# A change to a kernel

A Trainium2 kernel in raw Bass. Each change is traced through the code before it is run; then its result is given, and at the end why.

## The inputs

From the reference program:

~~~python
D_MODEL = 1024
BATCH = 1
SEQ = 256
DEPTH = 2
CHUNK = 64
QBLOCK = 128
HG_HEADS = 4
HG_DK = 128
HG_DV = 128
HG_WIDTH = HG_HEADS * HG_DK
SA_HEADS = 8
SA_DH = 64
SA_WIDTH = SA_HEADS * SA_DH
SA_LATENT = 128
IDX_HEADS = 4
IDX_DIM = 64
TOPK_MAX = 256
SB_HEADS = 8
SB_DH = 64
SB_WIDTH = SB_HEADS * SB_DH
N_BRANCH = 3
BRANCH_WIDTH = 512
D_FF = 2816
N_EXPERTS = 8
TOP_K_EXPERTS = 2
D_FF_EXPERT = 2816
N_DENSE = (DEPTH + 1) // 2
N_MOE = DEPTH // 2
PLE_DIM = 256
EPS = 1e-6
IN_SPLITS = (HG_WIDTH, HG_WIDTH, HG_HEADS * HG_DV, HG_HEADS * HG_DV,
             SA_WIDTH, SA_LATENT, IDX_HEADS * IDX_DIM, IDX_DIM, IDX_HEADS,
             SB_WIDTH, SB_WIDTH, SB_WIDTH, N_BRANCH * D_MODEL)
IN_WIDTH = sum(IN_SPLITS)
kernel_name = "hybrid_hgrn2_dsa_stickbreak_moe_block"
F32 = jnp.float32
_drawn_inputs = setup_inputs
def setup_inputs(seed: int = 0) -> dict:
    key = jax.random.key(seed)
    ks = jax.random.split(key, 24)
    D = D_MODEL
    def nrm(k, shape, fan_in):
        return jax.random.normal(k, shape, F32) * (fan_in ** -0.5)
    def gain(k, shape):
        return 1.0 + 0.02 * jax.random.normal(k, shape, F32)
    return {
        "x": jax.random.normal(ks[0], (BATCH, SEQ, D), F32),
        "p": jax.random.normal(ks[1], (DEPTH, BATCH, SEQ, PLE_DIM), F32),
        "lb_param": 0.1 * jax.random.normal(ks[2], (DEPTH, HG_WIDTH), F32),
        "norm_mix": gain(ks[3], (DEPTH, D)),
        "w_in": nrm(ks[4], (DEPTH, D, IN_WIDTH), D),
        "hg_onorm": gain(ks[5], (DEPTH, HG_DV)),
        "sa_cnorm": gain(ks[6], (DEPTH, SA_LATENT)),
        "sa_wk": nrm(ks[7], (DEPTH, SA_LATENT, SA_DH), SA_LATENT),
        "sa_wv": nrm(ks[8], (DEPTH, SA_LATENT, SA_DH), SA_LATENT),
        "w_branch": nrm(ks[9], (DEPTH, N_BRANCH, BRANCH_WIDTH, D), BRANCH_WIDTH),
        "w_out": nrm(ks[10], (DEPTH, D, D), D),
        "norm_ffn": gain(ks[11], (DEPTH, D)),
        "dense_wg": nrm(ks[12], (N_DENSE, D, D_FF), D),
        "dense_wu": nrm(ks[13], (N_DENSE, D, D_FF), D),
        "dense_wd": nrm(ks[14], (N_DENSE, D_FF, D), D_FF),
        "moe_router": nrm(ks[15], (N_MOE, D, N_EXPERTS), D),
        "moe_wg": nrm(ks[16], (N_MOE, N_EXPERTS, D, D_FF_EXPERT), D),
        "moe_wu": nrm(ks[17], (N_MOE, N_EXPERTS, D, D_FF_EXPERT), D),
        "moe_wd": nrm(ks[18], (N_MOE, N_EXPERTS, D_FF_EXPERT, D), D_FF_EXPERT),
        "norm_ple": gain(ks[19], (DEPTH, D)),
        "ple_gate": nrm(ks[20], (DEPTH, D, D), D),
        "ple_proj": nrm(ks[21], (DEPTH, PLE_DIM, D), PLE_DIM),
        "norm_final": gain(ks[22], (D,)),
    }
def setup_inputs(seed=0):
    import zlib
    import numpy as np
    out = dict(_drawn_inputs(seed))
    spreads = {}
    factors = {'lb_param': 5.36,
     'hg_onorm': 3.237,
     'sa_cnorm': 3.633,
     'norm_ple': 6.096,
     'norm_final': 2.832}
    for name, (base, spread) in spreads.items():
        noise = np.random.default_rng([zlib.crc32(name.encode()), seed]).standard_normal(out[name].shape)
        drawn = base * np.exp(spread * noise) if base else spread * noise
        out[name] = __import__('jax').numpy.asarray(drawn.astype(out[name].dtype))
    for name, factor in factors.items():
        out[name] = (out[name] * factor).astype(out[name].dtype)
    return out
~~~

## The kernel

This version passes the check below. Parts that the changes do not touch are left out, as marked.

~~~python
import concourse.bass as bass
from concourse import mybir
from contextlib import ExitStack
P = 128
SEQ, D = 256, 1024
DEPTH = 2
NT = SEQ // P
KC = D // P
WIDTH = 512
HG_H, SA_H, SB_H, DH, IDX_H = 4, 8, 8, 64, 4
TOPK = 64
FF = 2816
FS = 256
NS = FF // FS
NE = 8
# ... lines 16 to 43 left out
def build(nc, x, p, lb_param, norm_mix, w_in, hg_onorm, sa_cnorm, sa_wk, sa_wv, w_branch, w_out,
          norm_ffn, dense_wg, dense_wu, dense_wd, moe_router, moe_wg, moe_wu, moe_wd, norm_ple,
          ple_gate, ple_proj, norm_final, out):
    f32, f32r, i32, u32, u8 = (mybir.dt.float32, mybir.dt.float32r, mybir.dt.int32, mybir.dt.uint32,
                               mybir.dt.uint8)
    ALU, ACT, AX = mybir.AluOpType, mybir.ActivationFunctionType, mybir.AxisListType
    ctx = ExitStack()
    with ctx:
        def sb(name, cols, dt=f32):
            return ctx.enter_context(nc.sbuf_tensor(name, [P, cols], dt))
        def sem(name):
            return ctx.enter_context(nc.semaphore(name))
        h = sb("h", NT * D)
        whi, wlo = sb("whi", WR * GRAN, f32r), sb("wlo", WR * GRAN, f32r)
        ahi, alo = sb("ahi", 5120, f32r), sb("alo", 5120, f32r)
        ARENA = RAW * GRAN + 18688
        arena = sb("arena", ARENA)
        ident, later, ones = sb("ident", P), sb("later", P), sb("ones", P)
        cnorm, wk2, wv2 = sb("cnorm", P), sb("wk2", P), sb("wv2", P)
        slots_iota = sb("slots_iota", P)
        masks = sb("masks", 8 * P, u8)
        router = sb("router", KC * NE)
        lbp = sb("lbp", 2 * HG_H)
        lb, oml = sb("lb", 2 * HG_H), sb("oml", 2 * HG_H)
        lbt = sb("lbt", 4 * HG_H)
        neg_half = sb("neg_half", 8)
        small = sb("small", 111)
        gains = sb("gains", 6 * KC + DEPTH)
        psel = ahi[:, 4608:4864]
# ... lines 73 to 78 stand in the diff
            return ps[:, b * 512 + off:b * 512 + off + n]
        def raw(slot):
            return arena[:, slot * GRAN:(slot + 1) * GRAN]
        WORK = RAW * GRAN
        ZHG = WORK + 6144
        T = ZHG + 4096
        def wk(off, n):
            return arena[:, off:off + n]
        def zs(i, t, n=512):
            base = WORK + (2 * i + t) * 512 if i < 5 else ZHG + (2 * (i - 5) + t) * 512
            if i >= 9:
                base = WORK + (2 * (i - 9) + t) * 512
            return arena[:, base:base + n]
        def gate(i):
            return arena[:, WORK + 1024 * i:WORK + 1024 * i + 1024]
        gain_row = wk(ZHG, D)
        gain_rows = wk(ZHG, P)
        squares_out = wk(T + 5120, NT * D)
        def u_nat(t):
            return wk(ZHG + 1024 + t * D, D)
# ... lines 99 to 140 left out
        v_nat, v_stored, slots_done, slots_ready = (sem("v_natural"), sem("v_stored"), sem("slots_done"),
                                                    sem("slots_ready"))
# ... lines 143 to 145 left out
                                                      sem("total_done"))
        last_combined, out_scaled = sem("last_combined"), [sem("out_scaled0"), sem("out_scaled1")]
        onehot, ct_done, ct_out = sem("onehot"), sem("combT_done"), sem("combT_out")
# ... lines 149 to 155 stand in the diff
        o_tokens, o_up, o_silu, o_ff, o_tr = (sem("over_tokens"), sem("over_up"), sem("over_silu"), sem("over_ff"),
                                              sem("over_ffT_psum"))
        over_pos = sem("over_pos")
# ... lines 159 to 185 left out
        for j in range(1, NS):
            ORDER += [("up", j, 0), ("up", j, 1), ("down", j - 1, 0)]
        ORDER += [("down", NS - 1, 0)]
        def ff_granule(k, part, wg, wu, down):
            kind, j, q = ORDER[k]
            if kind == "down":
                return wide(down(j))
            return [(part(a, j, q).rearrange("(c p) f -> p c f", p=P), "gu", i) for i, a in enumerate((wg, wu))]
# ... lines 194 to 218 left out
        def h_ready(layer, stage, half):
            return 6 * layer + 2 * ("out", "ffn", "ple").index(stage) + half + 1
        QT, KT, K0, K1, BETA, SCAN = T, T + 1024, T + 2048, T + 3072, T + 4096, T + 7168
        SQT, IQT, IKT, CT, KT2, VD = T, WORK, WORK + 512, T + 1792, T + 2048, T + 2304
        PB, PT0, PT1 = T + 4096, T + 7168, (T, T + 2944)
        ISC, RELU = (WORK + 5120, WORK + 5248), (WORK + 5504, WORK + 1024)
        HQ, HK, HF, HS, HACC, HCROSS, HSG, HGS = (T, T + 1024, T + 2048, T + 3072, T + 4096, T + 5120, T + 5632,
                                                  T + 6656)
        HX = (ZHG, ZHG + 1024)
        PNAT = T + 7936
        SA_PARTS = [(8, 128, 0, 0), (4, 256, 1024, 8), (4, 256, 2048, 12)]
        DSIL, DFF = T, T + 512
# ... lines 231 to 238 left out
        LOGITS, COMB, SEL, POS = T, T + 32, T + 64, T + 96
        TOP, GAP = T + 128, T + 160
        VO, FFTO = T + 3072, T + 4096
        SIL, FFN_, CPN, CSB, Y = T + 256, T + 512, T + 768, T + 1024, T + 1536
# ... lines 243 to 248 stand in the diff
            return ap.rearrange("p (b two m) -> p b two m", two=2, m=m)
        def width_of(n):
# ... lines 251 to 280 left out
        def _(sp):
            def split(n):
                sp.wait_ge(lo_ready, 2 * (n + 1))
            for n in range(M0):
                if n < 2:
                    for t in range(NT):
                        o = t * D + 512 * n
# ... lines 288 to 305 left out
            for m in range(N_MOE):
# ... lines 307 to 310 left out
                def down(j):
# ... lines 312 to 337 left out
        def _(pool):
            count = [0]
            def link(ins):
                count[0] += 1
                ins.then_inc(pool_chain, 1)
                pool.wait_ge(pool_chain, count[0])
# ... lines 344 to 347 left out
            pool.affine_select(out=ident[:, :], in_=ident[:, :], compare_op=ALU.not_equal, fill=1.0,
                               base=0, pattern=[[-1, P]], channel_multiplier=1).then_inc(pool_consts, 1)
            pool.affine_select(out=later[:, :], in_=later[:, :], compare_op=ALU.is_ge, fill=1.0,
                               base=0, pattern=[[-1, P]], channel_multiplier=1).then_inc(pool_consts, 1)
            pool.iota(slots_iota[:, :], [[1, P]], base=0, channel_multiplier=0,
                      allow_small_or_imprecise_dtypes=True).then_inc(pool_consts, 1)
            pool.iota(token_ids[:, :], [[P, NT]], base=0, channel_multiplier=1,
                      allow_small_or_imprecise_dtypes=True).then_inc(token_ids_ready, 1)
            def build_masks():
                pool.wait_ge(pool_consts, 4)
                mf = wk(T, 8 * P)
                link(pool.memset(mf, 0.0))
                link(pool.tensor_copy(mf[:, 0:P], ident[:, :]))
                for i in range(7):
# ... lines 362 to 364 left out
                    link(pool.affine_select(out=v, in_=v, compare_op=ALU.is_ge, fill=0.0, base=0,
                                            pattern=[[-2 * m, P // (2 * m)], [0, m]], channel_multiplier=1))
                    link(pool.affine_select(out=v, in_=v, compare_op=ALU.is_ge, fill=0.0, base=m - 1,
                                            pattern=[[2 * m, P // (2 * m)], [0, m]], channel_multiplier=-1))
                pool.tensor_copy(masks[:, :], mf).then_inc(pool_consts, 1)
            def inverse_root(src, dst, n, over, ready, value, done):
                pool.wait_ge(ready, value)
                link(pool.tensor_scalar(src, src, 1.0 / over, EPS, ALU.mult, ALU.add))
                pool.tensor_tensor(dst, src, neg_half[:, 0:n], ALU.pow).then_inc(done, 1)
            def norm(r):
                inverse_root(ss, rstd(r), 2, D, squares, 2 * (r + 1), rstd_ready)
            def gather_rows():
# ... lines 377 to 380 left out
                for e in range(1, NE):
                    pool.wait_ge(slots_ready, e)
                    pool.wait_ge(gathered, 2 * e)
# ... lines 384 to 389 stand in the diff
                inverse_root(ss, rstd(3 * DEPTH), 2, D, squares, 2 * 3 * DEPTH + 4, rstd_ready)
            def sb_mask(layer, part):
                keep, beta = wk(K0 if part != 1 else K1, 1024), wk(BETA + 1024 * part, 1024)
                for k, (a, fill) in enumerate(((keep, 1.0), (beta, 0.0))):
# ... lines 394 to 396 left out
                    pool.affine_select(out=v, in_=v, compare_op=ALU.is_gt, fill=fill, base=0,
# ... lines 398 to 418 left out
        def _(act):
            def copy(dst, src):
                return nc.scalar.activation(dst, src, ACT.Copy)
            def split_hi(ring, src, w):
                for o, v in zip(halves(whi, ring, w), halves(src, 0, w)):
                    copy(o, v).then_inc(hi_ready, 1)
# ... lines 425 to 444 left out
            def hi_of_transposes(kind, half, r=None):
                for b in range(2):
# ... lines 447 to 449 left out
                    if r is None:
                        copy(ahi[:, o:o + 512], src).then_inc(at_hi, 2)
# ... lines 452 to 473 left out
            def mixer(layer, i):
                if i <= 21 and i != 13 or i >= 31:
                    act.wait_ge(pe_step, layer * N_STEPS + i + 1)
                if i == 0:
                    act.wait_ge(pool_consts, 5)
                    copy(wk(QT, 1024), bank(4, 1024)).then_inc(act_step, 1)
# ... lines 480 to 483 left out
                elif i in (4, 6, 8):
# ... lines 485 to 487 left out
                    copy(wk(dst, 1024), bank(first, 1024)).then_inc(act_step, 1)
                elif i == 5:
                    copy(wk(IQT, 512), bank(4))
                    copy(wk(IKT, 256), bank(5, 256)).then_inc(act_step, 1)
# ... lines 492 to 501 left out
                elif i == 10:
                    copy(ahi[:, 2048:3072], bank(4, 1024)).then_inc(act_step, 1)
                elif i == 11:
                    copy(wk(SQT, 1024), bank(6, 1024)).then_inc(act_step, 1)
                elif i == 12:
                    copy(wk(KT2, 512), bank(6)).then_inc(act_step, 1)
                elif i == 14:
                    exps(layer, 0)
                elif i in (16, 17, 18):
                    copy(wk((PT0, PT1[0], PT1[1])[i - 16], 1024), bank((4, 6, 4)[i - 16], 1024)).then_inc(act_step, 1)
# ... lines 512 to 517 left out
                elif i == 21:
                    nc.scalar.activation(wk(HF, 1024), bank(4, 1024), ACT.Sigmoid).then_inc(hg_sig, 1)
                    nc.scalar.activation(wk(HK, 1024), bank(4, 1024), ACT.Sigmoid, scale=-1.0).then_inc(hg_sig, 1)
                    copy(wk(HQ, 1024), bank(6, 1024)).then_inc(act_step, 1)
# ... lines 522 to 534 left out
            for layer in range(DEPTH):
                base = layer * L1
# ... lines 537 to 548 left out
                for g in range(G_OUT):
                    if g in SLICE_DONE:
                        s = SLICE_DONE[g]
                        act.wait_ge(gemm_done, base + g + 1)
# ... lines 553 to 594 left out
                def hi_of_p():
                    act.wait_ge(pt_ready, layer + 1)
                    copy(ahi[:, PT[layer]:PT[layer] + 512], bank(6 - layer)).then_inc(pt_hi, 1)
# ... lines 598 to 619 left out
                if layer == 0:
                    for k, (kind, j, q) in enumerate(ORDER):
                        if kind == "up" and q == 1:
                            act.wait_ge(gemm_done, base + G_FF + k + 1)
# ... lines 624 to 631 left out
                        if i is not None:
                            act.wait_ge(d_tr, i + 1)
                            o = 2048 + 512 * (i % 2)
                            copy(ahi[:, o:o + 512], bank(turned_bank(i))).then_inc(d_thi, 1)
                        convert(base + G_FF + k + WR)
                else:
                    act.wait_ge(rstd_ready, 5)
                    act.wait_ge(hg_natural, 2)
                    act.wait_ge(gemm_done, base + G_FF)
                    for t in range(NT):
                        nc.scalar.activation(ahi[:, t * D:(t + 1) * D], u_nat(t), ACT.Copy, scale=rstd(4, t)).then_inc(v_hi, 1)
                    act.wait_ge(gap, 1)
                    for i, sign in enumerate((-1.0, 1.0)):
# ... lines 645 to 647 left out
                    convert(base + G_OUT + 3 + WR)
                    def xg_hi_of(q, half, value):
                        act.wait_ge(gathered, value)
                        copy(ahi[:, XG + q * 1024 + half * 512:XG + q * 1024 + half * 512 + 512],
                             bank(6 + half)).then_inc(xg_hi, 1)
                    def comb_out(q, value):
                        act.wait_ge(ct_done, value)
# ... lines 655 to 661 stand in the diff
                            n, s = M0 + e * PER_E + k, e * NS + j
                            if kind == "up" and part == 0 and j > 0:
                                act.wait_ge(m_tr, s)
# ... lines 665 to 670 left out
                                act.wait_ge(gemm_done, n + 1)
                                nc.scalar.activation(wk(SIL, FS), bank(s % 2, FS), ACT.Silu).then_inc(m_silu, 1)
                            if k == PER_E - 2:
# ... lines 674 to 692 stand in the diff
                    with overflow(act):
                        with act.Fori(0, NE * NS) as u:
                            act.wait_ge(o_up, u + 1)
                            nc.scalar.activation(wk(SIL, FS), bank(0, FS), ACT.Silu).then_inc(o_silu, 1)
                first = base + G_PLE0 if layer == 0 else M0 + N_MOE
# ... lines 698 to 711 left out
                else:
                    for half in range(2):
                        if half == 1:
                            gate_of(layer, 1)
                        for t in range(NT):
                            act.wait_ge(h_last, 2 * half + t + 1)
                            nc.scalar.activation(squares_out[:, (2 * half + t) * 512:(2 * half + t + 1) * 512],
                                                 h[:, t * D + half * 512:t * D + half * 512 + 512], ACT.Square,
# ... lines 720 to 724 left out
        def _(dve):
            V = nc.vector
            count = [0]
            def link(ins):
                count[0] += 1
                ins.then_inc(dve_chain, 1)
                dve.wait_ge(dve_chain, count[0])
# ... lines 732 to 757 left out
            def sb_scan(layer, part):
# ... lines 759 to 770 left out
                V.tensor_tensor(b, b, scan[:, :, 1:n + 1], ALU.mult).then_inc(dve_step, 1)
# ... lines 772 to 813 left out
            def hg_build(level):
# ... lines 815 to 817 left out
                V.tensor_tensor(xs[:, :, 1, :], q[:, :, 1, :], f[:, :, 1, :], ALU.mult).then_inc(hg_x, 1)
            def mixer(layer, i):
# ... lines 820 to 894 left out
                elif i < 30:
# ... lines 896 to 911 left out
                    if level == 0:
                        dve.wait_ge(hg_gsig, layer + 1)
                        V.tensor_tensor(wk(ZHG + 3072, 1024), wk(ZHG + 3072, 1024), wk(HGS, 1024), ALU.mult).then_inc(hg_gs, 1)
# ... lines 915 to 917 left out
                elif i == 31:
                    dve.wait_ge(act_step, upto(ACT_STEPS, layer, 31))
                    V.reduce_sum(hss, wk(HSG, 1024).rearrange("p (a v) -> p a v", v=P), AX.X).then_inc(hg_ss, 1)
# ... lines 921 to 924 left out
                    V.tensor_tensor(o, o, hrstd.unsqueeze(2).broadcast_to([P, 8, P]), ALU.mult).then_inc(dve_step, 1)
                elif i == 32:
                    dve.wait_ge(act_step, upto(ACT_STEPS, layer, 32))
                    V.scalar_tensor_tensor(out=alo[:, 4096:5120], in0=bank(4, 1024), scalar=onorm(layer),
                                           in1=ahi[:, 4096:5120].bitcast(f32), op0=ALU.mult, op1=ALU.subtract).then_inc(dve_step, 1)
# ... lines 930 to 934 left out
            def lower_bounds():
# ... lines 936 to 948 left out
                V.tensor_scalar(oml[:, :], lb[:, :], -1.0, 1.0, ALU.mult, ALU.add).then_inc(lb_done, 1)
            for layer in range(DEPTH):
                base = layer * L1
# ... lines 952 to 963 left out
                for g in range(G_OUT):
                    if g in SLICE_DONE and SLICE_DONE[g] < 9 and SLICE_DONE[g] != 5:
                        s = SLICE_DONE[g]
                        dve.wait_ge(gemm_done, base + g + 1)
                        if s == 0:
                            dve.wait_ge(rstd_ready, 3 * layer + 1)
                        V.tensor_scalar(zs(s, 1, SLICES[s][1]), bank(2 * (s % 2) + 1, SLICES[s][1]), rstd(3 * layer, 1), None,
                                        ALU.mult).then_inc(acc_out_dve, 1)
                    if g >= G_BR:
# ... lines 973 to 976 left out
                        dve.wait_ge(gemm_done, base + g + 1)
# ... lines 978 to 981 left out
                        if bi > 0:
                            dve.wait_ge(acc_out_dve, upto(DVE_OUT, layer, A_BR + g - G_BR))
                            m = zs(9 + half, 0, 1024)
                            add = V.tensor_tensor(m, m, gt, ALU.add)
                            if bi == 2:
                                add.then_inc(merged_ready, 1)
# ... lines 988 to 998 left out
                def add_out(half):
                    dve.wait_ge(gemm_done, base + G_OUT + 2 * half + 2)
# ... lines 1001 to 1008 left out
                def times_gain(half):
                    dve.wait_ge(gain_row_landed, 16)
                    dve.wait_ge(h_half, h_ready(1, "out", half))
                    V.tensor_tensor(wk(ZHG + 1024, 2 * D).rearrange("p (t f) -> p t f", t=NT)[:, :, half * 512:half * 512 + 512],
                                    h_half_of(half), gain_row[:, half * 512:half * 512 + 512].unsqueeze(1)
                                    .broadcast_to([P, NT, 512]), ALU.mult).then_inc(hg_natural, 1)
# ... lines 1015 to 1027 left out
                if layer == 0:
# ... lines 1029 to 1032 left out
                    for k, (kind, j, q) in enumerate(ORDER):
                        if kind == "up" and q == 1:
                            for t in range(NT):
                                dve.wait_ge(d_silu, 2 * j + t + 1)
                                V.scalar_tensor_tensor(out=wk(DFF + t * FS, FS), in0=bank(up_bank(j) + t, FS, FS), scalar=rstd(1, t),
                                                       in1=wk(DSIL + t * FS, FS), op0=ALU.mult, op1=ALU.mult).then_inc(d_ff, 1)
# ... lines 1039 to 1041 left out
                        if kind == "down" and j == NS - 1:
                            for half in range(2):
                                if half == 0:
                                    dve.wait_ge(down_half, 1)
                                else:
                                    dve.wait_ge(gemm_done, base + G_PLE0)
# ... lines 1048 to 1050 left out
                else:
# ... lines 1052 to 1060 left out
                    for t in range(NT):
                        link(V.max(wk(TOP + 8 * t, 8), wk(LOGITS + 8 * t, 8)))
                        last = V.max_index(wk(TOP + 16 + 8 * t, 8).bitcast(u32), wk(TOP + 8 * t, 8), wk(LOGITS + 8 * t, 8))
                    link(last)
                    def by_tile(off, n, k):
                        return wk(off, NT * k).rearrange("p (t k) -> p t k", k=k)[:, :, 0:n]
                    V.tensor_tensor(by_tile(GAP, 1, 1), by_tile(TOP, 2, 8)[:, :, 1:2], by_tile(TOP, 2, 8)[:, :, 0:1], ALU.subtract)                        .then_inc(gap, 1)
                    link(V.tensor_copy(by_tile(GAP + 4, 2, 2),
                                       wk(TOP + 16, 16).bitcast(u32).rearrange("p (t k) -> p t k", k=8)[:, :, 0:2]))
                    one, two = by_tile(GAP + 16, 8, 8), by_tile(GAP + 32, 8, 8)
                    for i, o in enumerate((one, two)):
                        last = V.tensor_tensor(o, slots_iota[:, 0:NE].unsqueeze(1).broadcast_to([P, NT, NE]),
                                               by_tile(GAP + 4, 2, 2)[:, :, i:i + 1].broadcast_to([P, NT, NE]), ALU.is_equal)
                    link(last)
                    V.tensor_tensor(by_tile(SEL, 8, 16), one, two, ALU.add).then_inc(sel_ready, 1)
                    dve.wait_ge(gap_exp, 1)
                    for i, o in enumerate((one, two)):
                        w = by_tile(GAP + 10 + 2 * i, 1, 1).broadcast_to([P, NT, NE])
                        last = V.tensor_tensor(o, o, w, ALU.mult)
                    link(last)
                    link(V.tensor_tensor(by_tile(COMB, 8, 16), one, two, ALU.add))
                    for t in range(NT):
                        dve.wait_ge(v_hi, t + 1)
                        V.scalar_tensor_tensor(out=alo[:, t * D:(t + 1) * D], in0=u_nat(t), scalar=rstd(4, t),
                                               in1=ahi[:, t * D:(t + 1) * D].bitcast(f32), op0=ALU.mult, op1=ALU.subtract)                            .then_inc(v_lo, 1)
                    dve.wait_ge(pos_done, 1)
                    link(V.tensor_copy(by_tile(POS, 8, 16), bank(1, 16).rearrange("p (t k) -> p t k", k=8)))
                    def place_tokens(e, done, weighted=False):
                        for t in range(NT):
                            V.tensor_scalar(psel[:, t * P:(t + 1) * P], slots_iota[:, :], col(POS + 16 * t, e),
                                            col(SEL + 16 * t, e), ALU.is_equal, ALU.mult).then_inc(done, 1)
                        for t in range(NT if weighted else 0):
                            V.tensor_scalar(wk(CPN + t * P, P), slots_iota[:, :], col(POS + 16 * t, e),
                                            col(COMB + 16 * t, e), ALU.is_equal, ALU.mult).then_inc(done, 1)
                    def col(first, e):
                        return arena[:, bass.ds(e + first, 1)] if not isinstance(e, int) else wk(first + e, 1)
                    def xg_lo_of(q, half, value):
                        dve.wait_ge(xg_hi, value)
                        o = slice(XG + q * 1024 + half * 512, XG + q * 1024 + half * 512 + 512)
                        lo_of(alo[:, o], bank(6 + half), ahi[:, o]).then_inc(xg_lo, 1)
                    def ffT_lo(s, value):
# ... lines 1102 to 1110 stand in the diff
                    def y_lo(ready, o, n):
                        dve.wait_ge(m_y, ready)
                        lo_of(y_lo_[:, o:o + n], bank(2 + o // 512, n), y_hi[:, o:o + n]).then_inc(m_ylo, 1)
                    place_tokens(0, onehot)
                    convert(base + G_OUT + 3 + WR)
# ... lines 1116 to 1118 left out
                    link(V.reduce_max(wk(GAP + 48, 1), bank(4, 8), AX.X))
                    V.tensor_copy(biggest[:, :], wk(GAP + 48, 1)).then_inc(pos_ready, 1)
                    for e in range(NE):
                        q = e % 2
                        for k, (kind, j, part) in enumerate(ORDER):
# ... lines 1124 to 1131 stand in the diff
                            if k == PER_E - 1 and e == NE - 1:
                                for half in range(2):
                                    y_lo(NE + half, 512 * half, 512)
                            convert(n + WR, (lambda: ffT_lo(s, s + 1)) if k == PER_E - 3 else None)
# ... lines 1136 to 1148 stand in the diff
                                xg_lo_of(1 - q, j - 8, 2 * e + j - 8 + 3)
                    for half in range(2):
                        dve.wait_ge(last_combined, half + 1)
                        for t in range(NT):
# ... lines 1153 to 1159 stand in the diff
                        last.then_inc(over_pos, 1)
                        dve.wait_ge(over_pos, 1)
                        with dve.Fori(0, NE) as e:
                            place_tokens(e, o_onehot, weighted=True)
                            V.memset(wk(Y, 1024), 0.0)
# ... lines 1165 to 1168 left out
                            with dve.Fori(0, NS) as j:
                                dve.wait_ge(o_silu, e * NS + j + 1)
                                V.tensor_tensor(wk(FFN_, FS), wk(SIL, FS), bank(0, FS, FS), ALU.mult).then_inc(o_ff, 1)
# ... lines 1172 to 1174 left out
                                V.tensor_tensor(wk(Y, 1024), wk(Y, 1024), bank(2, 1024), ALU.add).then_inc(o_y, 1)
                                dve.wait_ge(o_y, e * NS + j + 1)
                            for t in range(NT):
                                dve.wait_ge(o_combined, e * 2 + t + 1)
                                add_to_h(h[:, t * D:(t + 1) * D], bank(6, 1024)).then_inc(o_added, 1)
                            dve.wait_ge(o_added, e * 2 + 2)
                    V.memset(wk(GAP, 1), 0.0).then_inc(h_half, 2)
                first = base + G_PLE0 if layer == 0 else M0 + N_MOE
# ... lines 1183 to 1187 left out
                def gated(half, t=None):
# ... lines 1189 to 1191 left out
                    link(V.tensor_tensor(wk(T + o, n), wk(T + o, n), bank(PROJ[half] + (t or 0), n), ALU.mult))
                    if t is None:
                        return add_to_h(h_half_of(half), wk(T + o, n).rearrange("p (t f) -> p t f", t=NT))
                    return add_to_h(h[:, t * D + half * 512:t * D + half * 512 + 512], wk(T + o, n))
# ... lines 1196 to 1202 left out
                else:
                    convert(first + 2 + WR)
                    for half in range(2):
# ... lines 1206 to 1209 left out
                        for t in range(NT):
                            o = slice(half * 512, half * 512 + 512)
                            V.tensor_tensor(u_nat(t)[:, o], h[:, t * D + half * 512:t * D + half * 512 + 512], gain_row[:, o],
                                            ALU.mult).then_inc(u_ready, 1)
                    dve.wait_ge(u_ready, 4)
            dve.wait_ge(rstd_ready, 3 * DEPTH + 1)
            V.tensor_scalar(u_nat(0), u_nat(0), rstd(3 * DEPTH, 0), None, ALU.mult).then_inc(out_scaled[0], 1)
        @block.tensor
        def _(pe):
# ... lines 1219 to 1303 left out
            def mixer(layer, i):
# ... lines 1305 to 1343 left out
                elif i == 10:
# ... lines 1345 to 1347 left out
                    for pair in range(SB_H // 2):
                        two = []
# ... lines 1350 to 1457 left out
            for layer in range(DEPTH):
                base = layer * L1
# ... lines 1460 to 1544 left out
                else:
# ... lines 1546 to 1569 left out
                    def gather(half, ready, onehot_value, done):
                        pe.wait_ge(ready, onehot_value)
                        for c in range(4):
                            for t in range(NT):
                                o = bank(6 + half, P, c * P)
                                vc = t * D + (4 * half + c) * P
# ... lines 1576 to 1578 left out
                    def tokens_of_slots():
# ... lines 1580 to 1582 left out
                        last.then_inc(slots_done, 1)
                    def turn_rows(half):
                        for c in range(4):
                            last = TE.transpose(bank(6 + half, P, c * P), wk(XN + (4 * half + c) * P, P), ident[:, :])
                        last.then_inc(gathered, 1)
                    pe.wait_ge(token_ids_ready, 1)
                    def comb_transposed(done=ct_done, begun=None):
                        for t in range(NT):
                            src = psel[:, t * P:(t + 1) * P].bitcast(f32) if begun is None else wk(CPN + t * P, P)
                            last = TE.transpose(bank(5, P, t * P), src, ident[:, :])
                            if t == 0 and begun is not None:
                                last.then_inc(begun, 1)
                        last.then_inc(done, 1)
                    def combine_half(q, t, half, o):
# ... lines 1597 to 1606 stand in the diff
                                             start=True, stop=True)
                        last.then_inc(done, 1)
                    def transpose_ff(s):
                        for c in range(2):
                            last = TE.transpose(bank(4, P, c * P), wk(FFN_ + c * P, P), ident[:, :])
                        last.then_inc(m_tr, 1)
# ... lines 1613 to 1619 stand in the diff
                            n, s = M0 + e * PER_E + k, e * NS + j
                            if kind == "up":
                                if k < 2:
                                    pe.wait_ge(xg_hi, 2 * e + k + 1)
                                    pe.wait_ge(xg_lo, 2 * e + k + 1)
# ... lines 1625 to 1633 left out
                                pe.wait_ge(m_ff, s + 2)
                                transpose_ff(s + 1)
                            pe.wait_ge(m_thi, s + 1)
# ... lines 1637 to 1643 stand in the diff
                                        .then_inc(done, 1)
# ... lines 1645 to 1676 stand in the diff
                    with overflow(pe):
                        with pe.Fori(0, NE) as e:
                            pe.wait_ge(o_onehot, e * 4 + 4)
                            comb_transposed(o_ct, o_used)
# ... lines 1681 to 1687 left out
                            with pe.Fori(0, NS) as j:
# ... lines 1689 to 1707 left out
                                for half in range(2):
                                    for c in range(2):
                                        last = TE.matmul(bank(2 + half), wk(FFTO + c * P, P),
                                                         over[:, c * D + half * 512:c * D + half * 512 + 512],
# ... lines 1712 to 1752 left out
~~~

## The check

Each version is built for the chip and then run in the instruction-level simulator with its race detector on. The run must end, and the outputs must be finite and agree with the reference within bounds. A version can fail by a data race, a semaphore race, a deadlock, NaN or inf, wrong values, a read of memory that it has not written, or a refusal by the build. The simulator fills memory that was never written with NaN and refuses most reads of bytes that still belong to an earlier tile.

## Change 1, to the kernel above

~~~diff
--- before.py
+++ after.py
@@ -73,6 +73,8 @@
         biggest = sb("biggest", 1, i32)
         token_of = sb("token_of_slot", NE, u32)
         token_ids = sb("token_ids", NT)
+        row_of = sb("row_of_token", 2 * NT, u32)
+        y_dram = nc.dram_tensor("y_rows", ((NE - 1) * P, D), f32).ap()
         v_dram = nc.dram_tensor("v_rows", (SEQ, D), f32).ap()
         ps = ctx.enter_context(nc.psum_tensor("ps", [P, 8 * 512], f32))
         def bank(b, n=512, off=0):
@@ -149,7 +151,9 @@
         gathered, xg_hi, xg_lo = sem("gathered"), sem("xg_hi"), sem("xg_lo")
         m_silu, m_ff, m_tr, m_thi, m_tlo = (sem("moe_silu"), sem("moe_ff"), sem("moe_ffT"),
                                             sem("moe_ffT_hi"), sem("moe_ffT_lo"))
-        m_y, m_ylo, combined, comb_added = sem("moe_y"), sem("moe_y_lo"), sem("combined"), sem("comb_added")
+        m_y, m_ylo, comb_added = sem("moe_y"), sem("moe_y_lo"), sem("comb_added")
+        y_stored, rows_ready, rows_added = sem("y_stored"), sem("rows_ready"), sem("rows_added")
+        rows_landed = [sem("rows_landed0"), sem("rows_landed1")]
         stored = sem("stored")
         o_landed, o_used, o_onehot, o_gathered, o_ct = (sem("over_landed"), sem("over_used"), sem("over_onehot"),
                                                         sem("over_gathered"), sem("over_combT"))
@@ -243,6 +247,8 @@
         y_hi, y_lo_, place_t = ahi[:, 0:D], alo[:, 0:D], ahi[:, D:D + 512]
         VT = T + 3072
         XN = T + 4096
+        ROWS = (XN, T + 3072)
+        KEPT, BASE, PICK, SHARE = T + 128, T + 144, T, T + 224
         XG, FFT = 2048, 4096
         PT = (4096, XG)
         def blocks(ap, m):
@@ -384,6 +390,17 @@
                     pool.indirect_dma_start(out=wk(XN, D), out_offset=None, in_=v_dram[:, :],
                                             in_offset=bass.IndirectOffsetOnAxis(ap=token_of[:, e:e + 1], axis=0))\
                         .then_inc(tokens_landed, 16)
+                    pool.wait_ge(m_y, e)
+                    pool.dma_start(y_dram[(e - 1) * P:e * P, :], wk(Y, D)).then_inc(y_stored, 16)
+                pool.wait_ge(y_stored, 16 * (NE - 1))
+                pool.wait_ge(rows_ready, 1)
+                pool.wait_ge(gathered, 2 * NE)
+                for i in range(2 * NT):
+                    if i >= 2:
+                        pool.wait_ge(rows_added, i - 1)
+                    pool.indirect_dma_start(out=wk(ROWS[i % 2], D), out_offset=None, in_=y_dram[:, :],
+                                            in_offset=bass.IndirectOffsetOnAxis(ap=row_of[:, i:i + 1], axis=0))\
+                        .then_inc(rows_landed[i % 2], 16)
             def last_norm():
                 pool.wait_ge(squares, 2 * 3 * DEPTH + 4)
                 link(pool.tensor_tensor(ss, last_ss[:, 0:2], last_ss[:, 2:4], ALU.add))
@@ -655,7 +672,6 @@
                         copy(place_t[:, q * 256:q * 256 + 256], bank(5, 256)).then_inc(ct_out, 1)
                     for half in range(2):
                         xg_hi_of(0, half, half + 1)
-                    comb_out(0, 1)
                     for e in range(NE):
                         q = e % 2
                         for k, (kind, j, part) in enumerate(ORDER):
@@ -674,19 +690,20 @@
                                 act.wait_ge(m_tr, s + 2)
                                 ffT_hi(s + 1)
                             if k == PER_E - 1:
-                                act.wait_ge(combined, 2 * e)
                                 if e < NE - 1:
+                                    if e > 0:
+                                        act.wait_ge(y_stored, 16 * e)
                                     act.wait_ge(gemm_done, n + 1)
-                                    copy(y_hi, bank(2, 1024)).then_inc(m_y, 1)
+                                    copy(wk(Y, 1024), bank(2, 1024)).then_inc(m_y, 1)
                                 else:
                                     for half in range(2):
                                         act.wait_ge(*((down_half, 2) if half == 0 else (gemm_done, n + 1)))
                                         copy(y_hi[:, half * 512:half * 512 + 512], bank(2 + half)).then_inc(m_y, 1)
                             convert(n + WR)
                             if kind == "down" and j == 6:
-                                if e + 1 < NE:
-                                    comb_out(1 - q, e + 2)
-                                else:
+                                if e + 1 == NE - 1:
+                                    comb_out(1 - q, 1)
+                                elif e == NE - 1:
                                     hi_of_p()
                             if kind == "down" and j in (8, 9) and e + 1 < NE:
                                 xg_hi_of(1 - q, j - 8, 2 * e + j - 8 + 3)
@@ -1102,9 +1119,27 @@
                         dve.wait_ge(m_thi, value)
                         o = slice(FFT + 256 * (s % 2), FFT + 256 * (s % 2) + 256)
                         lo_of(alo[:, o], bank(4, 256), ahi[:, o]).then_inc(m_tlo, 1)
-                    def add_combined(e, t):
-                        dve.wait_ge(combined, 2 * e + t + 1)
-                        return add_weighted(e, t, h[:, t * D:(t + 1) * D], bank(6, 1024)).then_inc(comb_added, 1)
+                    def rows_of_tokens():
+                        kept, base, pick = by_tile(KEPT, 8, 8), by_tile(BASE, 8, 8), by_tile(PICK, 8, 8)
+                        V.tensor_scalar(kept, by_tile(POS, 8, 16), float(P), None, ALU.is_lt)
+                        link(V.tensor_scalar(base, by_tile(POS, 8, 16), float(P - 1), None, ALU.min))
+                        link(V.memset(kept[:, :, NE - 1:NE], 0.0))
+                        link(V.scalar_tensor_tensor(out=base, in0=slots_iota[:, 0:NE].unsqueeze(1).broadcast_to([P, NT, NE]),
+                                                    scalar=float(P), in1=base, op0=ALU.mult, op1=ALU.add))
+                        for i, o in enumerate((one, two)):
+                            link(V.tensor_tensor(o, o, kept, ALU.mult))
+                            link(V.reduce_sum(wk(SHARE + 2 * i, 2), o, AX.X))
+                            link(V.tensor_scalar(pick, o, 0.0, None, ALU.is_gt))
+                            link(V.tensor_tensor(pick, pick, base, ALU.mult))
+                            link(V.reduce_sum(wk(SHARE + 4 + 2 * i, 2), pick, AX.X))
+                        V.tensor_copy(row_of[:, :], wk(SHARE + 4, 2 * NT)).then_inc(rows_ready, 1)
+                    def add_rows(i):
+                        t = i % 2
+                        dve.wait_ge(rows_landed[i % 2], 16 * (i // 2 + 1))
+                        view = h[:, t * D:(t + 1) * D]
+                        V.scalar_tensor_tensor(out=view, in0=wk(ROWS[i % 2], D), scalar=wk(SHARE + i, 1), in1=view,
+                                               op0=ALU.mult, op1=ALU.add).then_inc(rows_added, 1)
+                        dve.wait_ge(rows_added, i + 1)
                     def add_weighted(e, t, view, psum_view):
                         return V.scalar_tensor_tensor(out=view, in0=psum_view, scalar=col(COMB + 16 * t, e), in1=view,
                                                       op0=ALU.mult, op1=ALU.add)
@@ -1124,8 +1159,6 @@
                             n, s = M0 + e * PER_E + k, e * NS + j
                             if kind == "up" and part == 0 and j > 0:
                                 ffT_lo(s - 1, s)
-                            if k == 1 and e > 0:
-                                y_lo(e, 0, 1024)
                             if kind == "up" and part == 1:
                                 dve.wait_ge(m_silu, s + 1)
                                 V.tensor_tensor(wk(FFN_, FS), wk(SIL, FS), bank(s % 2, FS, FS), ALU.mult).then_inc(m_ff, 1)
@@ -1136,13 +1169,16 @@
                             if kind == "down" and j == 1 and e + 1 < NE:
                                 if e == 0:
                                     dve.wait_ge(gathered, 2)
-                                dve.wait_ge(ct_done, e + 1)
+                                else:
+                                    dve.wait_ge(slots_done, e)
                                 place_tokens(e + 1, onehot)
+                            if kind == "down" and j == 2 and e == 0:
+                                rows_of_tokens()
                             if kind == "down" and j == 3 and e + 1 < NE:
                                 dve.wait_ge(slots_done, e + 1)
                                 V.tensor_copy(token_of[:, e + 1:e + 2], bank(5, 1, SEQ)).then_inc(slots_ready, 1)
-                            if kind == "down" and j in (2, 4) and e > 0:
-                                add_combined(e - 1, (j - 2) // 2)
+                            if kind == "down" and j in (2, 4, 5, 7) and e == NE - 1:
+                                add_rows((2, 4, 5, 7).index(j))
                             if kind == "down" and j == 6 and e == NE - 1:
                                 lo_of_p()
                             if kind == "down" and j in (8, 9) and e + 1 < NE:
@@ -1153,7 +1189,7 @@
                             last = add_weighted(NE - 1, t, h[:, t * D + half * 512:t * D + half * 512 + 512],
                                                 bank((6 if half == 0 else 0) + t))
                         last.then_inc(comb_added, 1)
-                    dve.wait_ge(comb_added, 2 * NE)
+                    dve.wait_ge(comb_added, 2)
                     with overflow(dve):
                         for t in range(NT):
                             last = V.tensor_scalar(wk(POS + 16 * t, NE), wk(POS + 16 * t, NE), -float(P), None, ALU.add)
@@ -1597,10 +1633,6 @@
                         place, f = place_t[:, q * 256 + t * P:q * 256 + t * P + P], slice(half * 512, half * 512 + 512)
                         TE.matmul(o, place, y_hi[:, f], start=True, stop=False)
                         return TE.matmul(o, place, y_lo_[:, f], start=False, stop=True)
-                    def combine(q, t):
-                        for half in range(2):
-                            last = combine_half(q, t, half, bank(6 + half))
-                        last.then_inc(combined, 1)
                     def combine_over(q, t, done):
                         for half in range(2):
                             last = TE.matmul(bank(6 + half), wk(CSB + q * 256 + t * P, P), wk(Y + half * 512, 512),
@@ -1613,7 +1645,6 @@
                     pe.wait_ge(v_lo, NT)
                     for half in range(2):
                         gather(half, onehot, 2, gathered)
-                    comb_transposed()
                     for e in range(NE):
                         q = e % 2
                         for k, (kind, j, part) in enumerate(ORDER):
@@ -1637,7 +1668,6 @@
                             pe.wait_ge(m_tlo, s + 1)
                             if j == 0 and e > 0:
                                 pe.wait_ge(m_y, e)
-                                pe.wait_ge(m_ylo, e)
                             if k == PER_E - 1 and e == NE - 1:
                                 for half, done in ((0, down_half), (1, gemm_done)):
                                     by_half(n, n % WR, FFT + 256 * (s % 2), half, [bank(2 + half)], False, True, P)\
@@ -1645,32 +1675,27 @@
                             else:
                                 wide_granule(n, n % WR, FFT + 256 * (s % 2), [(bank(2), bank(3))],
                                              P, j == 0, j == NS - 1, last_slice if j == NS - 2 else None)
-                            if j in (2, 4) and e > 0:
-                                t = (j - 2) // 2
-                                if t == 1:
-                                    pe.wait_ge(comb_added, 2 * (e - 1) + 1)
-                                pe.wait_ge(xg_lo, 2 * e + 2)
-                                combine(1 - q, t)
                             if j == 2 and e + 1 < NE:
                                 pe.wait_ge(onehot, 2 * e + 4)
-                                pe.wait_ge(ct_out, e + 1)
+                                if e > 0:
+                                    pe.wait_ge(slots_ready, e)
                                 tokens_of_slots()
                             if j == 6:
-                                if e + 1 < NE:
+                                if e + 1 == NE - 1:
                                     pe.wait_ge(slots_ready, e + 1)
                                     comb_transposed()
-                                else:
-                                    pe.wait_ge(ct_out, NE)
+                                elif e == NE - 1:
+                                    pe.wait_ge(ct_out, 1)
                                     turn_p()
                             if j in (8, 9) and e + 1 < NE:
                                 if j == 8:
-                                    pe.wait_ge(comb_added, 2 * e)
+                                    pe.wait_ge(xg_lo, 2 * e + 2)
                                 pe.wait_ge(tokens_landed, 16 * (e + 1))
                                 turn_rows(j - 8)
-                    pe.wait_ge(comb_added, 2 * NE - 2)
+                    pe.wait_ge(xg_lo, 2 * NE)
                     for half in range(2):
                         pe.wait_ge(m_y, NE + half)
-                        pe.wait_ge(m_ylo, NE + half)
+                        pe.wait_ge(m_ylo, half + 1)
                         for t in range(NT):
                             last = combine_half(q, t, half, bank((6 if half == 0 else 0) + t))
                         last.then_inc(last_combined, 1)
~~~

### Trace

1. Diff hunks in order.
- Allocations: `row_of` [128, 4] u32 and DRAM `y_rows` [896, 1024]. Semaphore `combined` goes; `y_stored`, `rows_ready`, `rows_added` and two `rows_landed` come.
- Offsets: `ROWS` = (T+4096, T+3072), `KEPT` T+128, `BASE` T+144, `PICK` T, `SHARE` T+224.
- Pool: a store of Y per expert, then four indirect row gathers.
- ACT: `comb_out` only for expert 7; y of experts 0 to 6 goes to `Y`.
- DVE: `rows_of_tokens` and `add_rows` replace `add_combined`; `y_lo` only for the last expert; `comb_added` ends at 2.
- PE: `combine` goes, with changed guards on banks 2, 3, 5, 6 and 7.

2. Scratch columns. POS covers T+96..T+127. `KEPT` and `BASE` cover T+128..T+159, the old TOP values and indices, whose readers `max_index` and the copy into GAP+4 are earlier, linked DVE work. `one` and `two` are T+176..T+207, and GAP+48 is T+208. `SHARE` covers T+224..T+231, below SIL at T+256. `PICK` covers T..T+15, old logits, below COMB at T+32. Nothing overlaps a live value.

3. Chain inside `rows_of_tokens`. The `kept` compare carries no link. Could the memset or the multiply meet it unfinished? The next instruction, `base`, is linked. The DVE queue is strict FIFO by the Trainium skill's PSUM page, but that page's words about starting are not a visibility fence. The wait on a later DVE instruction's completion separates them; the vector page lists an intervening DVE op as removing the stale read. The kernel's `last`/`link(last)` pairs take the same form. Every later dependent pair is linked, including reuse of `pick` on the second trip.

4. Index arithmetic. A selected token at slot 5 of expert 3 has `base` = 3*128+5 = 389, its row in the block `(e - 1) * P:e * P` stored at trip e=4, rows 384..511. A token at slot 130 has `kept` 0, so share 0 and row 0. Expert 7 has `kept` 0 through the memset, so row index 1023 never leaves the sum. The largest row is 6*128+127 = 895, inside 896. `SHARE + 2*i + t` gives columns 0..3 and `row_of` column 2*i+t; `add_rows(i)` uses t = i%2 and scalar `SHARE + i`. These agree. Both lists already hold softmax weights because `gap_exp` and the multiply precede this point.

5. Y hand-off, first trip. At the end of expert 0 ACT copies banks 2 and 3 to `wk(Y, 1024)`, giving `m_y`=1. Pool in trip e=1 waits `m_y` 1 and stores rows 0..127, giving `y_stored` 16. At the end of expert 1 ACT waits `y_stored` 16 before overwriting Y. Middle trip: expert 4 waits 64, and four stores are done. Last: expert 6 waits 96, then `m_y`=7 and the seventh store makes 112. Only one store is in flight at a time, so no mixed count occurs. Y spans T+1536..T+2559, past CSB's end at T+1536 and below T+3072.

6. Can the Pool queue stop itself? Trip e gathers tokens for expert e after `slots_ready` e, at j=3 of expert e-1, and then waits for `m_y` e at the end of that expert. PE's `turn_rows` at j=8 needs from Pool only the gather, issued before that wait. `slots_ready` e+1 comes in expert e. There is no cycle.

7. Final gathers. `gathered` totals 2 + 7*2 = 16 = `2 * NE`, so XN has no reader left. `y_stored` 112 covers all DRAM rows before a read, which the DMA page requires because queues do not order it. i=0 fills XN, i=1 fills T+3072; i=2 waits `rows_added` 1 and i=3 waits 2. DVE waits 16, 16, 32, 32 on alternating semaphores, so each semaphore has one DMA in flight. `add_rows` waits on `rows_added` i+1, so the two additions per token tile in `h`, and the later `add_weighted`, are ordered.

8. T+3072 once carried VT/VO. Who else touches T+3072..T+4095 during expert 7? The printed VO use belongs to the overflow; VT's users stand in lines left out. Nothing printed writes there in the expert loop.

9. `psel` reuse. Formerly `place_tokens(e + 1)` waited for `ct_done`. Its readers before the overflow now are `gather` for expert 0 (closed by `gathered` 2), `tokens_of_slots` of the preceding trip (closed by `slots_done` e), and one `comb_transposed` at expert 6, j=6. The last finds expert 7's one-hot: PE waited `onehot` 16 at j=2. No later main-loop placement overwrites it; overflow placement follows `last_combined`, which depends on it.

10. Bank 5. Expert e writes column 256; PE waits `slots_ready` e first, so the previous DVE read is done. At expert 6, j=6, it waits `slots_ready` 7, then transposes into columns 0..255; ACT's `comb_out(1, 1)` reads them. At expert 7 `turn_p` waits `ct_out` 1. After the loop q=1, matching the slot written in `place_t`.

11. Banks 2 and 3. DVE's removed `y_lo` explains the lost `m_ylo` wait; ACT is the only reader for experts 0 to 6, and `m_y` e covers it. For expert 7, `m_y` becomes 8 and 9, matching `NE + half`; `m_ylo` becomes 1 and 2, matching `half + 1`.

12. Banks 6 and 7. With `combine` gone the users in the expert loop are `turn_rows` and its readers. At j=8 PE waits `xg_lo` 2e+2; DVE increments it after `xg_hi`, so both readers are finished. The final combine waits `xg_lo` 16, and 8 experts times 2 is 16. Banks 0 and 1 in the second half hold up-projections whose DVE reader finished before the last transpose via `m_ff`.

13. Does removing ACT's `combined` wait expose `y_hi`? Its sole write is now at expert 7 and its only reader the last combine. The old contents, v's high part, were read by `gather`, closed when ACT waited on `gathered`. `place_t` closes alike.

14. Expert 7 stall. DVE at j=2 waits for rows, which need Pool, `m_y` 7 and `rows_ready`. ACT produced `m_y` 7 at the end of expert 6, and `rows_ready` dates from expert 0. Nothing there needs a later DVE step. `comb_added` gets two increments, and the wait is for 2.

15. Legality: the new DVE operands are SBUF fp32 views, and Pool touches only SBUF and DRAM. `row_of` adds 16 bytes per partition; the total cannot be formed from the printed lines.

16. Weighing: no printed access lacks an order and each count matches. The riskiest new access is the indirect read of `y_dram` into XN, closed by `pool.wait_ge(y_stored, 16 * (NE - 1))` and `pool.wait_ge(gathered, 2 * NE)`. Residual risk lies in left-out users of T+1536..T+2559 and T+3072..T+4095. The forecast is a pass.

Verdict before the run: it passes the check (chance of passing: 82 in 100).

### Result

The version passed the check. It also gave the right result on a Trainium2 chip.

## Why change 1 passed

A near version failed with a semaphore race:

~~~text
SemaphoreRace: DVE (I-6694) waits for semaphore $207 rows_landed >= 16, which can be met by Pool (I-1489) (incremented it to 16) and also by Pool (I-1492) (incremented it to 32): on hardware the wait may pass after either.
~~~

From that version to this one:

~~~diff
--- before.py
+++ after.py
@@ -153,6 +153,6 @@
                                             sem("moe_ffT_hi"), sem("moe_ffT_lo"))
         m_y, m_ylo, comb_added = sem("moe_y"), sem("moe_y_lo"), sem("comb_added")
-        y_stored, rows_ready, rows_landed, rows_added = (sem("y_stored"), sem("rows_ready"), sem("rows_landed"),
-                                                         sem("rows_added"))
+        y_stored, rows_ready, rows_added = sem("y_stored"), sem("rows_ready"), sem("rows_added")
+        rows_landed = [sem("rows_landed0"), sem("rows_landed1")]
         stored = sem("stored")
         o_landed, o_used, o_onehot, o_gathered, o_ct = (sem("over_landed"), sem("over_used"), sem("over_onehot"),
@@ -401,5 +401,5 @@
                     pool.indirect_dma_start(out=wk(ROWS[i % 2], D), out_offset=None, in_=y_dram[:, :],
                                             in_offset=bass.IndirectOffsetOnAxis(ap=row_of[:, i:i + 1], axis=0))\
-                        .then_inc(rows_landed, 16)
+                        .then_inc(rows_landed[i % 2], 16)
             def last_norm():
                 pool.wait_ge(squares, 2 * 3 * DEPTH + 4)
@@ -1136,5 +1136,5 @@
                     def add_rows(i):
                         t = i % 2
-                        dve.wait_ge(rows_landed, 16 * (i + 1))
+                        dve.wait_ge(rows_landed[i % 2], 16 * (i // 2 + 1))
                         view = h[:, t * D:(t + 1) * D]
                         V.scalar_tensor_tensor(out=view, in0=wk(ROWS[i % 2], D), scalar=wk(SHARE + i, 1), in1=view,
~~~

The weakest place is the pair of row gathers at the tail of `gather_rows`. Pool holds back only `if i >= 2`, so gathers 0 and 1 are both in flight before DVE has consumed anything.

The near version counted all four on one `rows_landed`, and DVE waited for `16 * (i + 1)`. The message says that `>= 16` could be met by Pool (I-1489) or (I-1492), likely gathers 0 and 1. The Trainium skill's DMA page gives the chip's side: two DMAs in flight on one semaphore can fill each other's count, so 16 does not prove that gather 0 landed. `add_rows(0)` could then have read unfinished rows; that harm was not run on a chip.

This version increments `rows_landed[i % 2]` and waits for `16 * (i // 2 + 1)`. Each parity gets 16, then 32. Gather 2 reuses the even semaphore only after `pool.wait_ge(rows_added, i - 1)` with value 1, which follows DVE's wait for 16; gather 3 needs 2. So each semaphore has one gather in flight, and the same guards protect each buffer in `ROWS` until DVE has read it. Upstream, `pool.wait_ge(y_stored, 16 * (NE - 1))`, 112, lands all seven stores before any row is read.

The trace in hindsight. The forecast was right. Step 7 decided it: the waits 16, 16, 32, 32 on alternating semaphores, with one DMA in flight on each, recount correctly.

Step 2 leaves out a reader of TOP: the GAP subtraction also reads it; the later linked copy into GAP+4 precedes the overwrite.
Step 8, "The printed VO use belongs to the overflow": only VO's definition is printed, no use.
Step 13, "its only reader the last combine": DVE's `y_lo` also reads `y_hi`, after `m_y` 8 and 9.
Step 15, "the new DVE operands are SBUF fp32 views": `row_of`, which the `tensor_copy` writes, is u32.

Steps 8 and 16 left open users in lines not printed of T+3072..T+4095 and T+1536..T+2559. The checker found no conflict there, and the chip run gave the right result.

To carry over. When a change adds DMAs that refill alternating buffers, count how many are in flight before the first consumer wait, and check that each that is waited for by itself has its own semaphore and that reuse of a semaphore follows the wait for its previous count or the increments which that wait counted.
